# A change to a kernel

A Trainium2 kernel in Tile for eight cores. Each change is traced through the code before it is run; then its result is given, and at the end why.

## The inputs

From the reference program:

~~~python
D_MODEL = 2048
BATCH = 1
SEQ = 256
DEPTH = 1
ATTN_HEADS = 8
ATTN_HEAD_DIM = 128
MOBA_BLOCK = 256
MOBA_TOPK = 3
MOBA_Q_CHUNK = 64
REL_BUCKETS = 32
REL_MAX_DIST = 128
RET_HEADS = 8
RET_KEY_DIM = 128
RET_VAL_DIM = 256
RET_CHUNK = 128
ROPE_BASE = 10000.0
FFN_DIM = 5632
CONV_WIDTH = 3
EPS = 1e-6
ATTN_WIDTH = ATTN_HEADS * ATTN_HEAD_DIM
RET_QK_WIDTH = RET_HEADS * RET_KEY_DIM
RET_V_WIDTH = RET_HEADS * RET_VAL_DIM
IN_SPLITS = (ATTN_WIDTH, ATTN_WIDTH, ATTN_WIDTH, RET_QK_WIDTH, RET_QK_WIDTH,
             RET_V_WIDTH, RET_V_WIDTH, D_MODEL, D_MODEL)
IN_WIDTH = sum(IN_SPLITS)
N_MOD = 6
kernel_name = "hybrid_moba_retention_block"
_drawn_inputs = setup_float32
def setup_float32(seed: int = 0) -> dict:
    key = jax.random.key(0)
    ks = jax.random.split(key, 18)
    f32 = jnp.float32
    L = DEPTH
    def nrm(k, shape, scale):
        return jax.random.normal(k, shape, f32) * scale
    return {
        "x": nrm(ks[0], (BATCH, SEQ, D_MODEL), 1.0),
        "c": nrm(ks[1], (BATCH, D_MODEL), 1.0),
        "w_ada": nrm(ks[2], (L, D_MODEL, N_MOD * D_MODEL), D_MODEL ** -0.5),
        "b_ada": nrm(ks[3], (L, N_MOD * D_MODEL), 0.01),
        "norm1_g": 1.0 + nrm(ks[4], (L, D_MODEL), 0.02),
        "w_in": nrm(ks[5], (L, D_MODEL, IN_WIDTH), D_MODEL ** -0.5),
        "q_norm_g": 1.0 + nrm(ks[6], (L, ATTN_HEAD_DIM), 0.02),
        "k_norm_g": 1.0 + nrm(ks[7], (L, ATTN_HEAD_DIM), 0.02),
        "rel_bias": nrm(ks[8], (REL_BUCKETS, ATTN_HEADS), 0.3),
        "ret_norm_g": 1.0 + nrm(ks[9], (L, RET_V_WIDTH), 0.02),
        "w_attn_br": nrm(ks[10], (L, ATTN_WIDTH, D_MODEL), ATTN_WIDTH ** -0.5),
        "w_ret_br": nrm(ks[11], (L, RET_V_WIDTH, D_MODEL), RET_V_WIDTH ** -0.5),
        "w_o": nrm(ks[12], (L, D_MODEL, D_MODEL), D_MODEL ** -0.5),
        "norm2_g": 1.0 + nrm(ks[13], (L, D_MODEL), 0.02),
        "w_up": nrm(ks[14], (L, D_MODEL, 2 * FFN_DIM), D_MODEL ** -0.5),
        "conv_w": nrm(ks[15], (L, CONV_WIDTH, 2 * FFN_DIM), CONV_WIDTH ** -0.5),
        "conv_b": nrm(ks[16], (L, 2 * FFN_DIM), 0.01),
        "w_down": nrm(ks[17], (L, FFN_DIM, D_MODEL), FFN_DIM ** -0.5),
    }
def setup_float32(seed=0):
    import zlib
    import numpy as np
    out = dict(_drawn_inputs(seed))
    spreads = {}
    factors = {'b_ada': 3.424,
     'norm1_g': 5.321,
     'q_norm_g': 8.0,
     'k_norm_g': 8.0,
     'rel_bias': 10.779,
     'ret_norm_g': 8.0,
     'norm2_g': 14.28,
     'conv_b': 33.289}
    for name, (base, spread) in spreads.items():
        noise = np.random.default_rng([zlib.crc32(name.encode()), seed]).standard_normal(out[name].shape)
        drawn = base * np.exp(spread * noise) if base else spread * noise
        out[name] = __import__('jax').numpy.asarray(drawn.astype(out[name].dtype))
    for name, factor in factors.items():
        out[name] = (out[name] * factor).astype(out[name].dtype)
    return out
def setup_inputs():
    return {k: jnp.asarray(v).astype(jnp.bfloat16) for k, v in setup_float32(0).items()}
~~~

## The kernel

This version passes the check below.

~~~python
import math
import numpy as np
import ml_dtypes
import concourse.bass as bass
from concourse import mybir
BF = mybir.dt.bfloat16
F32 = mybir.dt.float32
ALU = mybir.AluOpType
ACT = mybir.ActivationFunctionType
AX = mybir.AxisListType
D = 2048
S = 256
KT = D // 128
FFN = 5632
FC = FFN // 8
EPS = 1e-6
GROUPS = [list(range(8))]
ALL8 = ("core_a", "core_b", "hbm")
def input_shard_spec():
    return {
        "x": (None, None, ALL8),
        "norm1_g": (None, ALL8),
        "norm2_g": (None, ALL8),
        "ret_norm_g": (None, ALL8),
        "rel_bias": (None, ALL8),
        "w_attn_br": (None, None, ALL8),
        "w_ret_br": (None, None, ALL8),
        "w_o": (None, None, ALL8),
        "w_down": (None, ALL8, None),
    }
def _bucket(n):
    n = np.maximum(np.asarray(n), 0)
    nf = np.maximum(n, 1).astype(np.float32)
    large = 16 + (np.log(nf / np.float32(16)) / np.float32(math.log(8.0)) * np.float32(16)).astype(np.int32)
    return np.where(n < 16, n, np.minimum(large, 31))
def _tables():
    onehot = np.zeros((33, 383), np.float32)
    for m in range(383):
        d = 255 - m
        if d >= 0:
            onehot[_bucket(d), m] = 1.0
        else:
            onehot[32, m] = 1.0
    half = 64
    freqs = np.power(np.float32(10000.0), -np.arange(half, dtype=np.float32) / half)
    ang = np.arange(S, dtype=np.float32)[None, :] * freqs[:, None]
    cos = np.concatenate([np.cos(ang), np.cos(ang)], 0)
    sin = np.concatenate([np.sin(ang), -np.sin(ang)], 0)
    rope = np.stack([cos, sin], 1)
    dec = np.zeros((8, 128, 256), np.float64)
    p = np.arange(128)[:, None]
    c = np.arange(256)[None, :]
    for h in range(8):
        g = 1.0 - 2.0 ** (-5.0 - h)
        dec[h] = np.where(c >= p, g ** np.maximum(c - p, 0), 0.0) * 128.0**-0.5
    eye = np.stack([np.eye(128), np.eye(128)[::-1]], 1)
    b = ml_dtypes.bfloat16
    return (onehot.astype(b), rope.astype(b), dec.astype(np.float32), eye.astype(b))
def kernel(tc, ins, outs):
    nc = tc.nc
    out = outs[0]
    onehot_np, rope_np, dec_np, eye_np = _tables()
    onehot_d = nc.inline_tensor(onehot_np, "onehot_tab")
    rope_d = nc.inline_tensor(rope_np, "rope_tab")
    dec_d = nc.inline_tensor(dec_np, "dec_tab")
    eye_d = nc.inline_tensor(eye_np, "eye_tab")
    ext_d = nc.dram_tensor("bias_ext", [1, 384], BF)
    V, A, T, G, SP = nc.vector, nc.scalar, nc.tensor, nc.gpsimd, nc.sync
    DI = mybir.DependencyInfo(mybir.DependencyClass.Sync, mybir.DependencyReason.DATA)
    pid = SP.partition_id()
    import contextlib
    with contextlib.ExitStack() as es:
        cst = es.enter_context(tc.sbuf_pool(name="cst", bufs=1))
        wp = es.enter_context(tc.sbuf_pool(name="wp", bufs=1))
        sb = es.enter_context(tc.sbuf_pool(name="sb", bufs=1))
        pa = es.enter_context(tc.psum_pool(name="pa", bufs=1))
        ssa = sb.tile([128, 8, 2], F32, name="ssa")
        hT8 = sb.tile([128, 2, 8, 256], BF, name="hT8")
        eva = sb.tile([128, 8, 256], BF, name="eva")
        evr = sb.tile([128, 8, 512], BF, name="evr")
        ev3s = [sb.tile([128, 8, 256], BF, name=f"ev3_{h}") for h in range(2)]
        ev4 = sb.tile([128, 2, 8, 260], BF, name="ev4")
        evs2 = sb.tile([128, 8, 2], BF, name="evs2")
        cc = es.enter_context(tc.collective(
            replica_groups=GROUPS, shared_outs=[t[:] for t in (ssa, hT8, eva, evr, *ev3s, ev4, evs2)], sems=18))
        free_sems = list(cc.sems)
        es.enter_context(tc.manual_schedule())
        def psum(tag, dt=F32):
            bufs = {"acc": 5, "tr": 2, "mv": 1}[tag]
            return pa.tile([128, 2048 // (2 if dt == BF else 4)], dt, tag=tag, bufs=bufs, name=tag)
        def xchg(dst, src, **kw):
            sem = free_sems.pop(0)
            cc.remote_dma_broadcast_einops(dst, src, remote_sem=sem, **kw)
            cc.wait_inc(sem, 16, acquire=[dst])
        chain = []
        def wload1(dst, src, depth=3):
            d = SP.dma_start(out=dst, in_=src)
            if len(chain) >= depth:
                tc.add_manual_dep(d.ins, chain[-depth].ins.name, DI, reason="bounded queue")
            chain.append(d)
            return d
        def wload(dst, src, parts=2, depth=3, gate=None):
            n = dst.shape[1]
            for a in range(0, n, n // parts):
                d = wload1(dst[:, a:a + n // parts, :], src[:, a:a + n // parts, :], depth)
                if gate is not None:
                    tc.add_manual_dep(d.ins, gate.ins.name, DI, reason="exchange first")
                    gate = None
        w8 = lambda name, shape=(KT, 256): wp.tile([128, *shape], BF, tag="w8", bufs=8, name=name)
        kview = lambda ap: ap.rearrange("(k p) n -> p k n", p=128)
        win = ins["w_in"]
        wup = ins["w_up"]
        ada = {}
        def adaload(sec, **kw):
            ada[sec] = w8(f"ada{sec}")
            wload(ada[sec][:], kview(ins["w_ada"][0, :, bass.ds(pid * 256 + sec * 2048, 256)]), **kw)
        def winload(dst, col, n, **kw):
            wload(dst, kview(win[0, :, bass.ds(pid * n + col, n)]), **kw)
        rowsC = cst.tile([16, 128], BF, name="rowsC")
        rowsP = cst.tile([20, 128], BF, name="rowsP")
        rowsB = cst.tile([44, 128], BF, name="rowsB")
        xs = sb.tile([128, 2, 256], BF, name="xs")
        A.dma_start(out=xs[:], in_=ins["x"].rearrange("o (h p) n -> p (o h) n", p=128))
        eye = cst.tile([128, 2, 128], BF, name="eye")
        G.dma_start(out=eye[:], in_=eye_d[:, :, :])
        ident = eye[:, 0, :]
        anti = eye[:, 1, :]
        A.dma_start(out=rowsC[:], in_=ins["c"].rearrange("o (r p) -> (o r) p", p=128))
        mhalf = cst.tile([128, 4], F32, name="mhalf")
        V.memset(mhalf[:], -0.5)
        warm = cst.tile([128, 2], F32, name="warm")
        A.activation(warm[:], mhalf[:, 0:2], ACT.Tanh)
        for a, n, nm in ((12, 2, "norm1_g"), (14, 2, "norm2_g"), (16, 2, "ret_norm_g"), (18, 1, "q_norm_g"),
                         (19, 1, "k_norm_g")):
            A.dma_start(out=rowsP[a:a + n, :], in_=ins[nm].rearrange("o (r p) -> (o r) p", p=128))
        adaload(1)
        SP.dma_start(out=rowsP[0:12, :],
                     in_=ins["b_ada"].rearrange("o (s n) -> (o s) n", s=6)[:, bass.ds(pid * 256, 256)]
                     .rearrange("s (j p) -> s j p", p=128))
        adaload(0)
        relc = cst.tile([33, 1], BF, name="relc")
        V.memset(relc[32:33, :], -1.0e30)
        onehot = cst.tile([33, 383], BF, name="onehot")
        rope = cst.tile([128, 2, 256], BF, name="rope")
        dec = cst.tile([128, 256], F32, name="dec")
        acts = [sb.tile([128, 256], BF, name=f"act{i}") for i in range(6)]
        V.memset(acts[5][64:128, :], 0.0)
        onesb = cst.tile([128, 1], BF, name="onesb")
        V.memset(onesb[:], 1.0)
        onesf = cst.tile([128, 128], F32, name="onesf")
        V.memset(onesf[:], 1.0)
        ss0 = sb.tile([128, 2], F32, name="ss0")
        junk = sb.tile([128, 256], BF, name="junk")
        for h in range(2):
            V.scalar_tensor_tensor(junk[:], xs[:, h, :], 1.0, xs[:, h, :], ALU.mult, ALU.mult,
                                   accum_out=ss0[:, h:h + 1])
        xchg(ssa[:], ss0[:], repeat="R p f -> S p R f")
        G.dma_start(out=relc[0:32, :], in_=ins["rel_bias"][:, :])
        G.dma_start(out=onehot[:], in_=onehot_d[:, :])
        wsec = {}
        def secload(nm, col, **kw):
            wsec[nm] = w8("w" + nm)
            winload(wsec[nm][:], col, 256, **kw)
        secload("vr", 5120)
        pt = psum("tr", BF)
        T.transpose(pt[:, 0:16], rowsC[:], ident[0:16, 0:16])
        colC = cst.tile([128, 16], F32, name="colC")
        V.tensor_copy(colC[:], pt[:, 0:16])
        th = sb.tile([128, 16], F32, name="th")
        A.activation(th[:], colC[:], ACT.Tanh, scale=0.5)
        pid_a = A.partition_id()
        cw = ins["conv_w"][0]
        for base, nt, src in ((0, 3, cw), (33, 1, ins["conv_b"])):
            for half in range(2):
                b0 = base + half * 5 * nt
                A.dma_start(out=rowsB[b0:b0 + 5 * nt, :],
                             in_=src[:, bass.ds(pid_a * FC + half * FFN, 640)].rearrange("o (r p) -> o r p", p=128))
                A.dma_start(out=rowsB[base + 10 * nt:base + 11 * nt, half * 64:half * 64 + 64],
                             in_=src[:, bass.ds(pid_a * FC + half * FFN + 640, 64)])
        pxr = psum("tr", BF)
        for h in range(2):
            for j in range(2):
                T.transpose(pxr[:, j * 256 + h * 128:j * 256 + h * 128 + 128], xs[:, h, j * 128:(j + 1) * 128], ident)
        xT = sb.tile([128, 2, 256], BF, name="xT")
        V.tensor_copy(xT[:].rearrange("p a b -> p (a b)"), pxr[:, 0:512])
        sc = sb.tile([128, 16], F32, name="sc")
        V.scalar_tensor_tensor(sc[:], th[:], 1.0, colC[:], ALU.add, ALU.mult)
        csil = sb.tile([128, 16], BF, name="csil")
        V.tensor_scalar(csil[:], sc[:], 0.5, None, ALU.mult)
        mod = sb.tile([128, 6, 2], F32, name="mod")
        def modmm(sec):
            pm = psum("mv")
            for kk in range(0, KT, 8):
                for j in range(2):
                    for k in range(kk, kk + 8):
                        T.matmul(pm[:, j:j + 1], lhsT=ada[sec][:, k, j * 128:(j + 1) * 128], rhs=csil[:, k:k + 1],
                                 start=k == 0 and j == 0, stop=k == KT - 1 and j == 1)
            return pm
        def modadd(sec, pm):
            V.tensor_tensor(mod[:, sec, :], pm[:, 0:2], b_adac[:, sec, :], ALU.add)
        rs1 = sb.tile([128, 2], F32, name="rs1")
        V.tensor_reduce(rs1[:], ssa[:].rearrange("p r h -> p h r"), op=ALU.add, axis=AX.X)
        V.tensor_scalar(rs1[:], rs1[:], 1.0 / D, EPS, ALU.mult, ALU.add)
        rstd1 = sb.tile([128, 2], F32, name="rstd1")
        G.tensor_tensor(rstd1[:], rs1[:], mhalf[:, 0:2], ALU.pow)
        xn = sb.tile([128, 2, 256], BF, tag="xn", bufs=1, name="xn")
        for h in range(2):
            V.tensor_scalar(xn[:, h, :], xs[:, h, :], rstd1[:, h:h + 1], None, ALU.mult)
        pm1 = modmm(1)
        pt2 = psum("tr", BF)
        T.transpose(pt2[:, 0:20], rowsP[:], ident[0:20, 0:20])
        colA = cst.tile([128, 20], F32, name="colA")
        V.tensor_copy(colA[:], pt2[:, 0:20])
        b_adac = colA[:, 0:12].rearrange("p (s j) -> p s j", j=2)
        g1c, g2c, grc = colA[:, 12:14], colA[:, 14:16], colA[:, 16:18]
        modadd(1, pm1)
        A1 = sb.tile([128, 2], F32, name="A1")
        V.scalar_tensor_tensor(A1[:], mod[:, 1, :], 1.0, g1c, ALU.add, ALU.mult)
        pxn = psum("tr", BF)
        for h in range(2):
            for j in range(2):
                T.transpose(pxn[:, j * 256 + h * 128:j * 256 + h * 128 + 128], xn[:, h, j * 128:(j + 1) * 128], ident)
        pm0 = modmm(0)
        modadd(0, pm0)
        hown = sb.tile([128, 2, 256], BF, name="hown")
        for j in range(2):
            ho = V.tensor_scalar(hown[:, j, :], pxn[:, j * 256:(j + 1) * 256], A1[:, j:j + 1], mod[:, 0, j:j + 1],
                                 ALU.mult, ALU.add)
            xchg(hT8[:, j], hown[:, j, :], repeat="R p f -> S p R f")
        def warm_pe(n):
            pw = psum("mv")
            for _ in range(n):
                T.matmul(pw[:, 0:256], lhsT=ident, rhs=xT[:, 0, :], start=True, stop=True)
        warm_pe(20)
        hT = [hT8[:, k % 2, k // 2, :] for k in range(KT)]
        KO = list(range(0, KT, 2)) + list(range(1, KT, 2))
        pe = psum("mv")
        T.matmul(pe[0:1, 0:383], lhsT=relc[:], rhs=onehot[:], start=True, stop=True)
        extr = sb.tile([1, 384], BF, name="extr")
        V.tensor_copy(extr[:, 0:383], pe[0:1, 0:383])
        G.dma_start(out=rope[:], in_=rope_d[:, :, :])
        G.dma_start(out=ext_d[:, 0:383], in_=extr[:, 0:383])
        biasT = cst.tile([128, 256], BF, name="biasT")
        G.dma_start(out=biasT[:], in_=bass.AP(ext_d, 0, [[1, 128], [1, 256]]))
        wqk2 = w8("wqk2")
        for i in range(2):
            winload(wqk2[:, :, i * 128:(i + 1) * 128], 3072 + 1024 * i, 128, gate=ho if i == 0 else None)
        SP.dma_start(out=dec[:], in_=dec_d[bass.ds(pid, 1), :, :].rearrange("o p c -> p (o c)"))
        secload("gr", 7168, parts=4)
        wqk = w8("wqk")
        for i in range(2):
            winload(wqk[:, :, i * 128:(i + 1) * 128], 1024 * i, 128)
        wv = wp.tile([128, KT, 128], BF, name="wv")
        winload(wv[:], 2048, 128)
        secload("ga", 9216, parts=4)
        secload("gb", 11264, parts=4)
        watt = wp.tile([128, 8, 256], BF, name="watt")
        wload(watt[:], kview(ins["w_attn_br"][0]), parts=2)
        wret = w8("wret")
        wload(wret[:], kview(ins["w_ret_br"][0]), parts=4)
        wo = w8("wo")
        wload(wo[:], kview(ins["w_o"][0]), parts=4, depth=4)
        adaload(2, parts=4, depth=4)
        adaload(4, parts=4, depth=4)
        up0 = []
        for half in range(2):
            t = w8(f"up0{half}")
            wload(t[:], kview(wup[0, :, bass.ds(pid * FC + half * FFN, 256)]), parts=4, depth=4)
            up0.append(t)
        up1 = wp.tile([128, KT, 2, 448], BF, name="up1")
        for half in range(2):
            for a in range(0, KT, 2):
                wload1(up1[:, a:a + 2, half, :], kview(wup[0, :, bass.ds(pid * FC + half * FFN + 256, 448)])[:, a:a + 2, :],
                       depth=4)
            if half == 0:
                adaload(3, parts=4, depth=4)
        wd = []
        for kt in range(0, 6, 2):
            t = w8(f"wd{kt}", (2, D))
            for i in range(2):
                rows = 128 if kt + i < 5 else 64
                wload1(t[0:rows, i, :], ins["w_down"][0, (kt + i) * 128:(kt + i) * 128 + rows, :])
                wd.append(t[:, i, :])
        adaload(5)
        pv = psum("acc")
        for h in range(2):
            for ks in (KO[:8], KO[8:]):
                for k in ks:
                    T.matmul(pv[:, h * 256:(h + 1) * 256], lhsT=hT[k][:, h * 128:(h + 1) * 128],
                             rhs=wsec["vr"][:, k, :], start=k == 0, stop=k == KT - 1)
        vR = sb.tile([128, 512], BF, name="vR")
        A.copy(vR[:], pv[:, :])
        pr = [psum("acc"), psum("acc")]
        qkr = sb.tile([128, 2, 256], BF, name="qkr")
        def rotate(qk):
            src = pr[qk][:, 0:256]
            t1 = sb.tile([128, 256], F32, tag="t1", bufs=1, name="t1")
            t2 = sb.tile([128, 256], F32, tag="t2", bufs=1, name="t2")
            V.tensor_tensor(t1[:], src, rope[:, 0, :], ALU.mult)
            V.tensor_tensor(t2[0:64, :], src[64:128, :], rope[64:128, 1, :], ALU.mult)
            V.tensor_tensor(t2[64:128, :], src[0:64, :], rope[0:64, 1, :], ALU.mult)
            V.tensor_tensor(qkr[:, qk, :], t1[:], t2[:], ALU.add)
        for qk in range(2):
            for k in range(KT):
                T.matmul(pr[qk][:, 0:256], lhsT=wqk2[:, k, qk * 128:(qk + 1) * 128], rhs=hT[k],
                         start=k == 0, stop=k == KT - 1)
            rotate(qk)
        tg = sb.tile([128, 512], BF, name="tg")
        sg = sb.tile([128, 512], BF, name="sg")
        grh = sb.tile([128, 2], F32, name="grh")
        V.tensor_scalar(grh[:], grc, 0.5, None, ALU.mult)
        def gr_mm(j):
            pg = psum("acc")
            for k in range(KT):
                T.matmul(pg[:, 0:256], lhsT=wsec["gr"][:, k, j * 128:(j + 1) * 128], rhs=hT[k],
                         start=k == 0, stop=k == KT - 1)
            A.activation(tg[:, j * 256:j * 256 + 256], pg[:, 0:256], ACT.Tanh, scale=0.5)
            return pg
        def gr_silu(j, pg):
            V.scalar_tensor_tensor(sg[:, j * 256:j * 256 + 256], tg[:, j * 256:j * 256 + 256], 1.0, pg[:, 0:256],
                                   ALU.add, ALU.mult)
        pg0 = gr_mm(0)
        pz = psum("acc")
        T.matmul(pz[:, 0:256], lhsT=qkr[:, 1, 0:128], rhs=qkr[:, 0, :], start=True, stop=True)
        T.matmul(pz[:, 256:384], lhsT=qkr[:, 1, 128:256], rhs=qkr[:, 0, 128:256], start=True, stop=True)
        sd = sb.tile([128, 384], BF, name="sd")
        V.tensor_tensor(sd[:, 0:256], pz[:, 0:256], dec[:], ALU.mult)
        V.tensor_tensor(sd[:, 256:384], pz[:, 256:384], dec[:, 0:128], ALU.mult)
        pg1 = gr_mm(1)
        py = psum("acc")
        T.matmul(py[:, 0:256], lhsT=sd[:, 0:128], rhs=vR[:, 0:256], start=True, stop=True)
        T.matmul(py[:, 256:512], lhsT=sd[:, 128:256], rhs=vR[:, 0:256], start=True, stop=False)
        T.matmul(py[:, 256:512], lhsT=sd[:, 256:384], rhs=vR[:, 256:512], start=False, stop=True)
        gr_silu(0, pg0)
        st = sb.tile([128, 2, 6], F32, name="st")
        mv = sb.tile([128, 2, 2], F32, name="mv_")
        for h in range(2):
            V.bn_stats(st[:, h, :], py[:, h * 256:(h + 1) * 256])
            V.bn_aggr(mv[:, h, :], st[:, h, :])
        ve = sb.tile([128, 2], F32, name="ve")
        V.tensor_scalar(ve[:], mv[:, :, 1], EPS, None, ALU.add)
        rsr = sb.tile([128, 2], F32, name="rsr")
        G.tensor_tensor(rsr[:], ve[:], mhalf[:, 0:2], ALU.pow)
        gr_silu(1, pg1)
        zr = sb.tile([128, 2, 256], BF, tag="xn", bufs=1, name="zr")
        for h in range(2):
            V.tensor_scalar(zr[:, h, :], py[:, h * 256:(h + 1) * 256], mv[:, h, 0:1], rsr[:, h:h + 1],
                            ALU.subtract, ALU.mult)
        pqk = [psum("acc"), psum("acc")]
        ss = sb.tile([128, 4], F32, name="ss")
        for h in range(2):
            for k in range(KT):
                T.matmul(pqk[h][:, 0:256], lhsT=hT[k][:, h * 128:(h + 1) * 128], rhs=wqk[:, k, :],
                         start=k == 0, stop=k == KT - 1)
            for qk in range(2):
                A.activation(junk[:, 0:128], pqk[h][:, qk * 128:qk * 128 + 128], ACT.Square,
                             accum_out=ss[:, h * 2 + qk:h * 2 + qk + 1])
            if h == 0:
                pzt = psum("tr", BF)
                for j in range(2):
                    for hh in range(2):
                        T.transpose(pzt[:, j * 256 + hh * 128:j * 256 + hh * 128 + 128],
                                    zr[:, hh, j * 128:(j + 1) * 128], ident)
                myr = sb.tile([128, 2, 256], BF, name="myr")
                for j in range(2):
                    V.scalar_tensor_tensor(myr[:, j, :], pzt[:, j * 256:j * 256 + 256], grh[:, j:j + 1],
                                           sg[:, j * 256:j * 256 + 256], ALU.mult, ALU.mult)
                xchg(evr[:], myr[:].rearrange("p a b -> p (a b)"), repeat="R p f -> S p R f")
        ssm = sb.tile([128, 4], F32, name="ssm")
        V.tensor_scalar(ssm[:], ss[:], 1.0 / 128, EPS, ALU.mult, ALU.add)
        rqk = sb.tile([128, 4], F32, name="rqk")
        G.tensor_tensor(rqk[:], ssm[:], mhalf[:], ALU.pow)
        qkn = sb.tile([128, 2, 2, 128], BF, name="qkn")
        for h in range(2):
            for qk in range(2):
                V.tensor_scalar(qkn[:, qk, h, :], pqk[h][:, qk * 128:qk * 128 + 128],
                                rqk[:, h * 2 + qk:h * 2 + qk + 1], None, ALU.mult)
        pva = psum("acc")
        for h in range(2):
            for k in range(KT):
                T.matmul(pva[:, h * 128:(h + 1) * 128], lhsT=hT[k][:, h * 128:(h + 1) * 128], rhs=wv[:, k, :],
                         start=k == 0, stop=k == KT - 1)
        vA = sb.tile([128, 2, 128], BF, name="vA")
        A.copy(vA[:].rearrange("p a b -> p (a b)"), pva[:, 0:256])
        pq = psum("tr", BF)
        for i in range(2):
            for h in range(2):
                T.transpose(pq[:, i * 256 + h * 128:i * 256 + h * 128 + 128], qkn[:, i, h, :], ident)
        qT = sb.tile([128, 256], BF, name="qT")
        kTt = sb.tile([128, 256], BF, name="kTt")
        V.tensor_scalar(qT[:], pq[:, 0:256], colA[:, 18:19], None, ALU.mult)
        V.tensor_scalar(kTt[:], pq[:, 256:512], colA[:, 19:20], 128.0**-0.5, ALU.mult, ALU.mult)
        def gate_mm(nm, ks, p, **kw):
            for k in ks:
                for j in range(2):
                    T.matmul(p[:, j * 256:(j + 1) * 256], lhsT=wsec[nm][:, k, j * 128:(j + 1) * 128],
                             rhs=hT[k], start=k == 0 and j == 0, stop=k == KT - 1 and j == 1)
        def gate_tanh(nm, p):
            t = sb.tile([128, 2, 256], BF, name="t" + nm)
            A.activation(t[:].rearrange("p a b -> p (a b)"), p[:], ACT.Tanh, scale=0.5)
            return t
        pga = psum("acc")
        gate_mm("ga", range(0, 4), pga)
        ps = psum("acc")
        s0, s1 = ps[:, 0:128], ps[:, 128:384]
        T.matmul(s0, lhsT=qT[:, 0:128], rhs=kTt[:, 0:128], start=True, stop=False)
        T.matmul(s0, lhsT=anti, rhs=biasT[:, 128:256], start=False, stop=True)
        T.matmul(s1, lhsT=qT[:, 128:256], rhs=kTt[:, :], start=True, stop=False)
        T.matmul(s1, lhsT=anti, rhs=biasT[:, 0:256], start=False, stop=True)
        nmx = sb.tile([128, 2], F32, name="nmx")
        sm = sb.tile([128, 2], F32, name="sm")
        pe_ = sb.tile([128, 384], F32, name="pexp")
        pn = sb.tile([128, 384], BF, name="pn")
        rsm = sb.tile([128, 2], F32, name="rsm")
        for h, (a, b) in enumerate(((0, 128), (128, 384))):
            V.tensor_reduce(nmx[:, h:h + 1], ps[:, a:b], op=ALU.max, axis=AX.X, negate=True)
            A.activation(pe_[:, a:b], ps[:, a:b], ACT.Exp, bias=nmx[:, h:h + 1], accum_out=sm[:, h:h + 1])
        V.reciprocal(rsm[:], sm[:])
        for h, (a, b) in enumerate(((0, 128), (128, 384))):
            V.tensor_scalar(pn[:, a:b], pe_[:, a:b], rsm[:, h:h + 1], None, ALU.mult)
        gate_mm("ga", range(4, 12), pga)
        pp = psum("tr", BF)
        for i in range(3):
            T.transpose(pp[:, i * 128:(i + 1) * 128], pn[:, i * 128:(i + 1) * 128], ident)
        pT = sb.tile([128, 384], BF, name="pT")
        V.tensor_copy(pT[:], pp[:, 0:384])
        gate_mm("ga", range(12, 16), pga)
        tga = gate_tanh("ga", pga)
        po = psum("acc")
        T.matmul(po[:, 0:128], lhsT=vA[:, 0, :], rhs=pT[:, 0:128], start=True, stop=True)
        T.matmul(po[:, 128:256], lhsT=vA[:, 0, :], rhs=pT[:, 128:256], start=True, stop=False)
        T.matmul(po[:, 128:256], lhsT=vA[:, 1, :], rhs=pT[:, 256:384], start=False, stop=True)
        mya = sb.tile([128, 256], BF, name="mya")
        V.tensor_copy(mya[:], po[:, 0:256])
        xchg(eva[:], mya[:], repeat="R p f -> S p R f")
        pgb = psum("acc")
        gate_mm("gb", range(16), pgb)
        tgb = gate_tanh("gb", pgb)
        A.activation(warm[:], mhalf[:, 0:2], ACT.Silu)
        x1T = sb.tile([128, 2, 256], F32, name="x1T")
        x1b = sb.tile([128, 2, 256], BF, name="x1b")
        pba = psum("acc")
        for j in range(2):
            for r in range(8):
                T.matmul(pba[:, j * 256:(j + 1) * 256], lhsT=watt[:, r, j * 128:(j + 1) * 128], rhs=eva[:, r, :],
                         start=r == 0, stop=r == 7)
        u1 = sb.tile([128, 2, 256], F32, name="u1")
        V.scalar_tensor_tensor(u1[:], tga[:], 1.0, pba[:].rearrange("p (j t) -> p j t", j=2), ALU.add, ALU.mult)
        for h in range(2):
            hs = slice(h * 128, (h + 1) * 128)
            pb = psum("acc")
            for j in range(2):
                for k in range(KT):
                    o = 256 * (k % 2) + h * 128
                    T.matmul(pb[:, j * 128:j * 128 + 128], lhsT=wret[:, k, j * 128:(j + 1) * 128],
                             rhs=evr[:, k // 2, o:o + 128], start=k == 0, stop=k == KT - 1)
            u2 = sb.tile([128, 2, 128], F32, tag="u2", bufs=2, name="u2")
            V.scalar_tensor_tensor(u2[:], tgb[:, :, hs], 1.0, pb[:, 0:256].rearrange("p (j t) -> p j t", j=2),
                                   ALU.add, ALU.mult)
            m3 = sb.tile([128, 2, 128], BF, tag="m3", bufs=2, name="m3")
            V.tensor_tensor(m3[:], u1[:, :, hs], u2[:], ALU.add)
            xchg(ev3s[h][:], m3[:].rearrange("p a b -> p (a b)"), repeat="R p f -> S p R f")
        ptb = psum("tr", BF)
        T.transpose(ptb[:, 0:44], rowsB[:], ident[0:44, 0:44])
        cv = cst.tile([128, 4, 11], F32, name="cv")
        wsum = cst.tile([128, 11], F32, name="wsum")
        V.tensor_copy(cv[:, 0:3, 0:5], ptb[:, 0:15].rearrange("p (a b) -> p a b", a=3))
        V.tensor_copy(cv[:, 0:3, 5:10], ptb[:, 15:30].rearrange("p (a b) -> p a b", a=3))
        V.tensor_copy(cv[:, 0:3, 10], ptb[:, 30:33])
        V.tensor_copy(cv[:, 3, :], ptb[:, 33:44])
        V.tensor_tensor(wsum[:], cv[:, 0, :], cv[:, 1, :], ALU.add)
        V.tensor_tensor(wsum[:], wsum[:], cv[:, 2, :], ALU.add)
        gate1h = sb.tile([128, 2], F32, name="gate1h")
        A2 = sb.tile([128, 2], F32, name="A2")
        m4s = [sb.tile([128, 260], BF, name=f"m4_{h}") for h in range(2)]
        for h in range(2):
            for j in range(2):
                V.memset(m4s[h][:, j * 129 + 128:j * 129 + 129], 0.0)
        s2b = sb.tile([128, 2], BF, name="s2b")
        def wo_mm(h):
            p = psum("acc")
            for j in range(2):
                for k in range(KT):
                    T.matmul(p[:, j * 128:j * 128 + 128], lhsT=wo[:, k, j * 128:(j + 1) * 128],
                             rhs=ev3s[h][:, k // 2, (k % 2) * 128:(k % 2) * 128 + 128], start=k == 0, stop=k == KT - 1)
            return p
        def x1_half(h, p):
            hs = slice(h * 128, (h + 1) * 128)
            sq = sb.tile([128, 2, 128], BF, tag="sq", bufs=2, name="sq")
            for j in range(2):
                V.scalar_tensor_tensor(x1T[:, j, hs], p[:, j * 128:j * 128 + 128], gate1h[:, j:j + 1], xT[:, j, hs],
                                       ALU.mult, ALU.add)
                A.activation(sq[:, j, :], x1T[:, j, hs], ACT.Square)
            return sq
        def ss_mm(h, sq):
            pss = psum("mv")
            for j in range(2):
                T.matmul(pss[:, 0:1], lhsT=sq[:, j, :], rhs=onesb[:], start=j == 0, stop=j == 1)
            V.tensor_copy(m4s[h][:, 258:260].bitcast(F32), pss[:, 0:1])
        def z_half(h):
            hs = slice(h * 128, (h + 1) * 128)
            for j in range(2):
                zi = V.tensor_scalar(m4s[h][:, j * 129:j * 129 + 128], x1T[:, j, hs], A2[:, j:j + 1], None, ALU.mult)
        def send4(h):
            xchg(ev4[:, h].bitcast(F32), m4s[h][:].bitcast(F32), repeat="R p f -> S p R f")
        po0 = wo_mm(0)
        pm2 = modmm(2)
        modadd(2, pm2)
        V.tensor_scalar(gate1h[:], mod[:, 2, :], 0.5, None, ALU.mult)
        sq0 = x1_half(0, po0)
        po1 = wo_mm(1)
        ss_mm(0, sq0)
        sq1 = x1_half(1, po1)
        pm4 = modmm(4)
        modadd(4, pm4)
        V.scalar_tensor_tensor(A2[:], mod[:, 4, :], 1.0, g2c, ALU.add, ALU.mult)
        z_half(0)
        send4(0)
        ss_mm(1, sq1)
        z_half(1)
        send4(1)
        warm_pe(20)
        G.tensor_copy(x1b[:], x1T[:])
        wmix = wp.tile([128, KT, 128], BF, name="wmix")
        def up_w(ti, k):
            if ti == 10:
                return wmix[:, k, :]
            part, c = divmod(ti, 5)
            if c < 2:
                return up0[part][:, k, c * 128:(c + 1) * 128]
            return up1[:, k, part, (c - 2) * 128:(c - 1) * 128]
        rb = sb.tile([128, 2, 128], F32, name="rb")
        def rstd2(h):
            tot = sb.tile([128, 1], F32, tag="tot", bufs=2, name="tot")
            V.tensor_reduce(tot[:], ev4[:, h, :, 258:260].bitcast(F32).rearrange("p r o -> p (r o)"),
                            op=ALU.add, axis=AX.X)
            V.tensor_scalar(tot[:], tot[:], 1.0 / D, EPS, ALU.mult, ALU.add)
            rst = sb.tile([128, 1], F32, tag="rst", bufs=2, name="rst")
            G.tensor_tensor(rst[:], tot[:], mhalf[:, 0:1], ALU.pow)
            dg = sb.tile([128, 128], F32, tag="dg", bufs=2, name="dg")
            V.tensor_scalar(dg[:], ident, rst[:, 0:1], None, ALU.mult)
            return dg
        def rstd2b(h, dg):
            prb = psum("mv")
            T.matmul(prb[:, 0:128], lhsT=onesf[:], rhs=dg[:], start=True, stop=True)
            A.copy(rb[:, h, :], prb[:, 0:128])
        def up_mm(p, ti, hs):
            for k in range(KT):
                o = (k % 2) * 129
                if hs == [0, 1]:
                    dst, rhs = p[:, 0:258], ev4[:, :, k // 2, o:o + 129]
                elif hs == "s":
                    dst, rhs = p, ev4[:, 1, k // 2, o + 128:o + 129]
                elif hs == "m":
                    dst, rhs = p[:, 0:256], ev4[:, :, k // 2, o:o + 128]
                else:
                    dst, rhs = p[:, hs * 128:hs * 128 + 128], ev4[:, hs, k // 2, o:o + 128]
                T.matmul(dst, lhsT=up_w(ti, k), rhs=rhs, start=k == 0, stop=k == KT - 1)
        stage = {}
        us = {}
        def evac_main(ti, view):
            us[ti] = sb.tile([128, 258], BF, tag="ub", bufs=9, name="ub")
            V.tensor_tensor(us[ti][:, 2:258].rearrange("p (h t) -> p h t", h=2), view, rb[:], ALU.mult)
        def evac(ti, s):
            u = us[ti]
            cbt = sb.tile([128, 1], F32, tag="cbt", bufs=4, name="cbt")
            V.tensor_scalar(u[:, 0:2], s.to_broadcast([128, 2]), -1.0, None, ALU.mult)
            V.scalar_tensor_tensor(cbt[:], s, wsum[:, ti:ti + 1], cv[:, 3, ti:ti + 1], ALU.mult, ALU.add)
            a1 = sb.tile([128, 256], F32, tag="a1", bufs=3, name="a1")
            A.activation(a1[:], u[:, 2:258], ACT.Identity, bias=cbt[:], scale=cv[:, 2, ti:ti + 1])
            b1 = sb.tile([128, 256], F32, tag="b1", bufs=3, name="b1")
            A.activation(b1[:], u[:, 1:257], ACT.Copy, scale=cv[:, 1, ti:ti + 1])
            stage[ti] = (u, (a1, b1))
        def tap1(ti):
            u, a1 = stage[ti]
            a2 = sb.tile([128, 256], F32, tag="a2", bufs=3, name="a2")
            G.tensor_tensor(a2[:], a1[0][:], a1[1][:], ALU.add)
            stage[ti] = (u, a2)
        def tap0(ti):
            u, a2 = stage[ti]
            a3 = sb.tile([128, 256], F32, tag="a3", bufs=6, name="a3")
            V.scalar_tensor_tensor(a3[:], u[:, 0:256], cv[:, 0, ti:ti + 1], a2[:], ALU.mult, ALU.add)
            stage[ti] = a3
            if ti >= 5:
                sgt = sb.tile([128, 256], F32, tag="sgt", bufs=2, name="sgt")
                src, dst = (a3[:], sgt[:]) if ti < 10 else (a3[64:128, :], sgt[0:64, :])
                A.activation(dst, src, ACT.Silu)
                stage["s", ti] = dst
        def prod(ti):
            if ti < 5:
                return
            if ti < 10:
                G.tensor_tensor(acts[ti - 5][:], stage[ti - 5][:], stage["s", ti], ALU.mult)
            else:
                G.tensor_tensor(acts[5][0:64, :], stage[10][0:64, :], stage["s", ti], ALU.mult)
        fifo = []
        def step(ti=None, s=None):
            fifo.append(ti)
            n = len(fifo)
            for lag, f in ((3, prod), (2, tap0), (1, tap1)):
                if n > lag and fifo[n - 1 - lag] is not None:
                    f(fifo[n - 1 - lag])
            if ti is not None:
                evac(ti, s)
        dg2 = sb.tile([128, 2, 128], BF, name="dg2")
        ev5 = [t[:].rearrange("p r n -> p (r n)")[:, j * 1024:(j + 1) * 1024].rearrange("p (r n) -> p r n", r=8)
               for t in (eva, evr) for j in range(2)]
        ev6 = [hT8[0:64, 0], hT8[0:64, 1]]
        for h in range(2):
            ev6.append(ev4[0:64, h].rearrange("p r n -> p (r n)")[:, 0:2048].rearrange("p (r n) -> p r n", r=8))
        m6s = [sb.tile([64, 256], BF, name=f"m6_{q}") for q in range(4)]
        def down_mm(q, kts, ps):
            for nt in range(16):
                o = (nt % 8) * 64
                for kt in kts:
                    T.matmul(ps[nt // 8][:, o:o + 64], lhsT=wd[kt][:, nt * 128:(nt + 1) * 128],
                             rhs=acts[kt][:, q * 64:q * 64 + 64], start=kt == 0 and nt % 8 == 0,
                             stop=kt == 5 and nt % 8 == 7)
        def down_out(q, ps):
            P = ev3s[q // 2][:].rearrange("p a b -> p (a b)")[:, (q % 2) * 1024:(q % 2) * 1024 + 1024]
            V.tensor_copy(P[:, 0:512], ps[0][:])
            V.tensor_copy(P[:, 512:768], ps[1][:, 0:256])
            A.copy(P[:, 768:1024], ps[1][:, 256:512])
            xchg(ev5[q], P, rearrange="R p (S f) -> S p R f")
        def finish(q):
            ts = slice(q * 64, q * 64 + 64)
            pf = psum("acc")
            for j in range(2):
                T.matmul(pf[0:64, j * 128:j * 128 + 128], lhsT=x1b[:, j, ts], rhs=ident, start=j == 0, stop=False)
            for s in range(8):
                for j in range(2):
                    T.matmul(pf[0:64, j * 128:j * 128 + 128], lhsT=ev5[q][:, s, j * 64:j * 64 + 64], rhs=dg2[:, j, :],
                             start=False, stop=s == 7 and j == 1)
            V.tensor_copy(m6s[q][:], pf[0:64, 0:256])
            xchg(ev6[q], m6s[q][:], repeat="R p f -> S p R f")
            SP.dma_start(out=out[0, ts, :].rearrange("t (r n) -> t r n", r=8), in_=ev6[q])
        pair = [(ti, psum("acc")) for ti in (0, 1)]
        for h in range(2):
            for n, (ti, p) in enumerate(pair):
                up_mm(p, ti, h)
                if n == 0:
                    dgs = rstd2(h)
            rstd2b(h, dgs)
        for ti, p in pair:
            evac_main(ti, p[:, 0:256].rearrange("p (h t) -> p h t", h=2))
        def up_main(ti):
            p = psum("acc")
            up_mm(p, ti, "m")
            evac_main(ti, p[:, 0:256].rearrange("p (h t) -> p h t", h=2))
        for ti in (5, 6, 2, 3, 4):
            up_main(ti)
        A.copy(wmix[:, :, 0:64], up1[:, :, 0, 384:448])
        pm3 = modmm(3)
        modadd(3, pm3)
        V.tensor_copy(s2b[:], mod[:, 3, :])
        xchg(evs2[:], s2b[:], repeat="R p f -> S p R f")
        V.tensor_copy(ev4[:, 1, :, 128:258:129], evs2[:])
        up_main(7)
        A.copy(wmix[:, :, 64:128], up1[:, :, 1, 384:448])
        held = (0, 5, 1, 6, 2, 7, 3, 4)
        pss = psum("mv")
        for ti in held:
            up_mm(pss[:, ti:ti + 1], ti, "s")
        sS = sb.tile([128, 8], F32, name="sS")
        V.tensor_copy(sS[:], pss[:, 0:8])
        V.memset(wd[5][64:128, :], 0.0)
        todo = list(held)
        def drain(n):
            for _ in range(n):
                ti = todo.pop(0)
                step(ti, sS[:, ti:ti + 1])
        drain(2)
        for ti, n in ((8, 5), (9, 1), (10, 0)):
            p = psum("acc")
            up_mm(p, ti, [0, 1])
            drain(n)
            evac_main(ti, p[:, 0:258].rearrange("p (h t) -> p h t", h=2)[:, :, 0:128])
            step(ti, p[:, 257:258])
        for _ in range(3):
            step()
        ps = {q: [psum("acc"), psum("acc")] for q in (0, 1)}
        for q in (0, 1):
            down_mm(q, range(0, 3), ps[q])
        for q in (0, 1):
            down_mm(q, range(3, 6), ps[q])
            down_out(q, ps[q])
        pm5 = modmm(5)
        modadd(5, pm5)
        for j in range(2):
            V.tensor_scalar(dg2[:, j, :], ident, mod[:, 5, j:j + 1], None, ALU.mult)
        ps = {q: [psum("acc"), psum("acc")] for q in (2, 3)}
        down_mm(2, range(6), ps[2])
        down_out(2, ps[2])
        finish(0)
        down_mm(3, range(6), ps[3])
        down_out(3, ps[3])
        for q in (1, 2, 3):
            finish(q)
~~~

## The check

Each version is built for the chip and then run in the instruction-level simulator with its race detector on. The run must end, and the outputs must be finite and agree with the reference within bounds. A version can fail by a data race, a semaphore race, a deadlock, NaN or inf, wrong values, a read of memory that it has not written, or a refusal by the build. The simulator fills memory that was never written with NaN and refuses most reads of bytes that still belong to an earlier tile. Tile gives a tile its slot at its first write; tiles of one tag take their slots in the order in which the code first writes them, while other ready work may be reordered; a deadlock over slots is found when the kernel is built.

## Change 1, to the kernel above

~~~diff
--- before.py
+++ after.py
@@ -267,13 +267,13 @@
             t = w8(f"up0{half}")
             wload(t[:], kview(wup[0, :, bass.ds(pid * FC + half * FFN, 256)]), parts=4, depth=4)
             up0.append(t)
+            if half == 0:
+                adaload(3, parts=4, depth=4)
         up1 = wp.tile([128, KT, 2, 448], BF, name="up1")
         for half in range(2):
             for a in range(0, KT, 2):
                 wload1(up1[:, a:a + 2, half, :], kview(wup[0, :, bass.ds(pid * FC + half * FFN + 256, 448)])[:, a:a + 2, :],
                        depth=4)
-            if half == 0:
-                adaload(3, parts=4, depth=4)
         wd = []
         for kt in range(0, 6, 2):
             t = w8(f"wd{kt}", (2, D))
@@ -647,35 +647,37 @@
             p = psum("acc")
             up_mm(p, ti, "m")
             evac_main(ti, p[:, 0:256].rearrange("p (h t) -> p h t", h=2))
-        for ti in (5, 6, 2, 3, 4):
-            up_main(ti)
-        A.copy(wmix[:, :, 0:64], up1[:, :, 0, 384:448])
         pm3 = modmm(3)
         modadd(3, pm3)
         V.tensor_copy(s2b[:], mod[:, 3, :])
         xchg(evs2[:], s2b[:], repeat="R p f -> S p R f")
+        up_main(5)
+        up_main(6)
         V.tensor_copy(ev4[:, 1, :, 128:258:129], evs2[:])
-        up_main(7)
-        A.copy(wmix[:, :, 64:128], up1[:, :, 1, 384:448])
-        held = (0, 5, 1, 6, 2, 7, 3, 4)
         pss = psum("mv")
-        for ti in held:
-            up_mm(pss[:, ti:ti + 1], ti, "s")
+        held = (0, 5, 1, 6)
+        for n, ti in enumerate(held):
+            up_mm(pss[:, n:n + 1], ti, "s")
         sS = sb.tile([128, 8], F32, name="sS")
-        V.tensor_copy(sS[:], pss[:, 0:8])
-        V.memset(wd[5][64:128, :], 0.0)
+        V.tensor_copy(sS[:, 0:4], pss[:, 0:4])
         todo = list(held)
         def drain(n):
             for _ in range(n):
                 ti = todo.pop(0)
-                step(ti, sS[:, ti:ti + 1])
+                step(ti, sS[:, 4 - len(todo) - 1:4 - len(todo)])
         drain(2)
-        for ti, n in ((8, 5), (9, 1), (10, 0)):
+        for ti in (2, 3, 4, 7, 8, 9, 10):
             p = psum("acc")
             up_mm(p, ti, [0, 1])
-            drain(n)
+            if ti in (2, 3):
+                drain(1)
             evac_main(ti, p[:, 0:258].rearrange("p (h t) -> p h t", h=2)[:, :, 0:128])
             step(ti, p[:, 257:258])
+            if ti in (4, 7):
+                o = 0 if ti == 4 else 1
+                V.tensor_copy(wmix[:, :, o * 64:o * 64 + 64], up1[:, :, o, 384:448])
+            if ti == 8:
+                V.memset(wd[5][64:128, :].bitcast(F32), 0.0)
         for _ in range(3):
             step()
         ps = {q: [psum("acc"), psum("acc")] for q in (0, 1)}
~~~

### Trace

1. The hunks.
   - Load order: `adaload(3)` moves from between the halves of `up1` to between `up00` and `up01`. It touches tag `w8` (8 slots), the SP queue and `chain`.
   - The `(5, 6, 2, 3, 4)` loop goes. `modmm(3)`, `modadd(3)` and the `evs2` exchange move ahead of `up_main(5)` and `up_main(6)`, touching tags `mv` and `acc` and one semaphore.
   - `held` shrinks to `(0, 5, 1, 6)`. `pss` and `sS` are indexed by position instead of by `ti`.
   - Tiles 2, 3, 4 and 7 join 8, 9 and 10 on the `[0, 1]` path, with a new interleave of `drain`.
   - The `wmix` copies move from ScalarE to VectorE, after ti 4 and ti 7.
   - The `wd[5]` memset moves after ti 8 and is issued as F32.

2. Slots of `w8`. First writes, in order, are ada1, ada0, vr, wqk2, gr, wqk, ga, gb, wret, wo, ada2, ada4, up00, ada3, up01, wd0, wd2, wd4, ada5. The first eight fill the slots. Does any later load wait for a reader that waits for that load?
   - ada3 is the 14th and needs six releases: ada1, ada0, vr, wqk2, gr, wqk. The last reader of wqk is the `pqk` loop, which needs only earlier loads.
   - up01 needs a seventh, ga, read by `gate_mm("ga", ...)`. wd0 needs gb, wd2 needs wret, wd4 and ada5 need two of wo and ada2.
   - Those readers, `wo_mm(0)`, `modmm(2)` and `wo_mm(1)`, all precede the up-projections and use no tile loaded later.

   Every awaited release lies ahead of any use of the waiting tile, so there is no cycle. The `chain[-depth]` edges only point backwards.

3. Names: `ada[3]` is set by the moved `adaload(3)` long before `modmm(3)` is traced. `up0.append(t)` precedes the inserted lines, so `up0[0]` and `up0[1]` keep their meaning.

4. Bank `mv`, one buffer. The order is prb for h=0, prb for h=1, pm3, pss, then pm5. pm3 waits for `A.copy(rb[:, h, :], prb[:, 0:128])`. pss waits for `modadd(3, pm3)` on VectorE. Ahead of that on VectorE stand the two `evac_main` calls of the pair, which need only `rb` and banks already computed. Nothing there waits on pss. No cycle.

5. Exchange of `evs2`. There are still 18 pops: 1 + 2 + 1 + 1 + 2 + 2 + 1 + 4 + 4, matching `sems=18`. Each semaphore is used once with 16. `s2b` is written by `V.tensor_copy(s2b[:], mod[:, 3, :])` before the send and never rewritten. `evs2` has no earlier user, so an early arrival from a faster core harms nothing. `V.tensor_copy(ev4[:, 1, :, 128:258:129], evs2[:])` follows the wait with its `acquire=[dst]`. The engine that carries the wait is not printed, but the senders need nothing that comes after this point on another core.

6. Does the write into `ev4` clash with readers? It touches columns 128 and 257 of half 1. The "m" matmuls of 5 and 6 read 0:128 and 129:257, and `rstd2` reads 258:260. The first readers of the new columns are the `"s"` matmuls, traced afterwards and ordered by Tile's RAW edge.

   Later remote writes land in `ev4` through `ev6[2]` and `ev6[3]`. A sender reaches `finish(2)` only after receiving every core's `ev5[2]`, which each core sends after its last `up_mm`. That closes the cross-core hazard.

7. Held values. `up_mm(pss[:, n:n + 1], ti, "s")` runs n=0..3 for ti 0, 5, 1, 6. Each group starts with `start=k == 0`, which by the Trainium skill's PSUM page clears bits and not data. The groups run one after another, so completed columns survive. `sS[:, 0:4]` is filled; 4:8 stays unwritten. In `drain` the pop leaves lengths 3, 2, 1, 0, giving slices 0:1, 1:2, 2:3, 3:4. These match ti 0, 5, 1, 6, and columns 4:8 are never read.

8. The `[0, 1]` path for ti 2. rhs is `ev4[:, :, k // 2, o:o + 129]`, 2 × 129 = 258 columns, 1032 bytes, inside one bank. Column 128 receives half 0's padding, set to 0.0 in `m4s`; 257 receives the shift term. The view takes 0:128 and 129:257, and `p[:, 257:258]` is the unscaled shift, as the "s" product is. For ti 7, `divmod(7, 5)` is (1, 2), so weights are `up1[:, k, 1, 0:128]`. All 7 tiles have their own evacuation, and 0, 1, 5, 6 were evacuated earlier.

9. Pipeline order. `fifo` becomes 0, 5, 1, 2, 6, 3, 4, 7, 8, 9, 10, then three None.
   - First: prod(5) runs at n=5, and tap0(0) ran at n=3.
   - Middle: prod(7) is at n=11, and tap0(2) ran at n=6. prod(9) is at n=13, and tap0(4) ran at n=9.
   - Last: prod(10) is at n=14, after tap0(10) at n=13.

   No product reads a `stage` entry still holding a tuple.

10. Tags. Even under strict rotation the 10th tile, for ti 9, would need the 4th, ti 2, freed at n=11 and wanted at n=12. For `ub` (9 slots), order is 0, 1, 5, 6, 2, 3, 4, 7, 8, 9, 10; the tenth needs u0, last read at n=3. `a1`, `b1`, `a2` live one step and have 3 slots; `sgt` has 2 for consecutive steps 4, 7, 10, 11, 12, 13. `acc` holds at most five, and each p is finished by `evac_main` and `evac` in its own trip.

11. `wmix`. ti 4 gives o=0 and fills 0:64 from `up1[:, :, 0, 384:448]`; ti 7 gives o=1 and fills 64:128 from half 1. ti 10 reads all of it afterwards. SBUF to SBUF bf16 copies are legal on VectorE, and one-input, so they add no instruction with two inputs in different quadrants.

12. The memset. `wd[5]` is `t[:, 1, :]`, 2048 bf16, starting 4096 bytes into the tile, so 1024 F32 words align. Zero has the same bytes in either dtype. The load fills rows 0:64 only, so partitions 64:128 are disjoint. Is it before the first read? `down_mm(q, range(3, 6), ...)` comes after the whole loop, and Tile orders the read. The code already uses `bitcast(F32)` on `ev4` and `m4s`, with bf16 reads of `ev4` tracked.

13. Weighing. No fault followed from any step. The riskiest new access is the full 258-column read of `ev4` by tiles 2, 3, 4 and 7 soon after the shift columns are overwritten. It is closed by `V.tensor_copy(ev4[:, 1, :, 128:258:129], evs2[:])` standing before those matmuls. What remains is in unprinted exchange code. The forecast is a pass.

Verdict before the run: it passes the check (chance of passing: 90 in 100).

### Result

The version passed the check.

## Why change 1 passed

A near version read memory that it had not written, or went out of bounds:

~~~text
concourse.bass_interp.WorkerFailure: Worker process crashed during simulation: 1 (exit code 1), 2 (exit code 1), 5 (exit code 1), 6 (exit code 1), 7 (exit code 1), 8 (exit code 1)
Worker 1 raised RuntimeError: Attempt to read data for psum tensor mv_1245 (id: 44) accessed memory that's potentially conflicting with
- mv_1162 (line 90, id: 40)
(The other workers' errors are in this exception's `raised`, and on stderr.)
~~~

From that version to this one:

~~~diff
--- before.py
+++ after.py
@@ -657,13 +657,13 @@
         pss = psum("mv")
         held = (0, 5, 1, 6)
-        for ti in held:
-            up_mm(pss[:, ti:ti + 1], ti, "s")
+        for n, ti in enumerate(held):
+            up_mm(pss[:, n:n + 1], ti, "s")
         sS = sb.tile([128, 8], F32, name="sS")
-        V.tensor_copy(sS[:], pss[:, 0:8])
+        V.tensor_copy(sS[:, 0:4], pss[:, 0:4])
         todo = list(held)
         def drain(n):
             for _ in range(n):
                 ti = todo.pop(0)
-                step(ti, sS[:, ti:ti + 1])
+                step(ti, sS[:, 4 - len(todo) - 1:4 - len(todo)])
         drain(2)
         for ti in (2, 3, 4, 7, 8, 9, 10):
~~~

The easiest place to break is `pss`, the one-slot `mv` bank. The cut from eight held tiles to `held = (0, 5, 1, 6)` leaves only four columns written. The rule comes from the section on the check, and the message agrees with it: most reads of bytes that still belong to an earlier tile are refused.

The near version kept `pss[:, ti:ti + 1]`, so columns 0, 5, 1 and 6 were written, yet `V.tensor_copy(sS[:], pss[:, 0:8])` read 2, 3, 4 and 7 as well. The message names psum tensor `mv_1245` conflicting with `mv_1162`. It does not quote the reading line; the former is very likely `pss`, and the latter likely a `prb`, whose matmul wrote columns 0:128, while `pm3` in between wrote only 0:2.

This version packs the columns with `pss[:, n:n + 1]`, n = 0 to 3, copies exactly `pss[:, 0:4]`, and `drain` reads `sS` slices 0:1, 1:2, 2:3, 3:4 for tiles 0, 5, 1, 6. In the original kernel `held` listed all of 0 to 7, so every column of the 0:8 copy was written. What the near version would give on a chip is not run; its `drain` would use only the columns it wrote.

The trace in hindsight. Step 7 decided it: four packed columns, `sS[:, 0:4]` filled, slices 0:1 to 3:4 matching tiles 0, 5, 1, 6. Recounted: 18 exchanges, six releases for ada3, prod(7) at n=11, at most four live `a3`, 258 columns in 1032 bytes. Step 13 ranked the `ev4` read as riskiest, whereas the near version broke at `pss`, which step 7 had closed. Step 5 rested on unprinted code for the wait; `cc.wait_inc` here executes nothing and holds no engine, and later uses of `evs2` on this core wait. The pass settles in simulation that the earlier exchange and the new load order neither deadlock nor race.

To carry over. When a change shortens the list of columns written into a reused PSUM tile, compare the exact columns written with the range the evacuating copy reads, and then with the index each consumer uses.
